# A change to a kernel

A Trainium2 kernel in raw Bass. Each change is traced through the code before it is run; then its result is given, and at the end why.

## The inputs

From the reference program:

~~~python
D_MODEL = 1024
BATCH = 1
SEQ = 256
DEPTH = 4
GRID_W = 64
CTX_LEN = 256
N_MIXERS = 3
N_A = (DEPTH + 2) // 3
N_B = (DEPTH + 1) // 3
N_C = DEPTH // 3
D_FF = 2816
FFN_CONV = 3
A_HEADS = 16
A_KV_HEADS = 4
A_HEAD_DIM = 64
A_WINDOW = 128
A_BLOCK = 128
ROPE_BASE = 10000.0
B_HEADS = 8
B_HEAD_DIM = 128
B_CONV = 3
B_CHUNK = 64
C_HEADS = 4
C_KEY_DIM = 128
C_VAL_DIM = 256
C_GATE_RANK = 16
C_GATE_TAU = 16.0
C_CHUNK = 64
NORM_EPS = 1e-5
DN_ALPHA = (2 * DEPTH) ** 0.25
DN_BETA = (8 * DEPTH) ** -0.25
kernel_name = 'hybrid_interleaved_swa_gdn_gla_prefix_dit'
~~~

The reference program's inputs, by name, type and shape:

~~~text
x: float32 [1, 256, 1024]
c: float32 [1, 1024]
ctx: float32 [1, 256, 1024]
c_ctx: float32 [1024]
ada_w: float32 [4, 1024, 6144]
ada_b: float32 [4, 6144]
ln_g: float32 [4, 2, 1024]
ln_b: float32 [4, 2, 1024]
ffn_w_up: float32 [4, 1024, 5632]
ffn_conv_w: float32 [4, 3, 2816]
ffn_conv_b: float32 [4, 2816]
ffn_w_down: float32 [4, 2816, 1024]
attn_w_qkv: float32 [2, 1024, 1536]
attn_sink: float32 [2, 16]
attn_w_o: float32 [2, 1024, 1024]
gdn_w_in: float32 [1, 1024, 4128]
gdn_conv_w: float32 [1, 3, 3072]
gdn_a_log: float32 [1, 2, 8]
gdn_dt_bias: float32 [1, 2, 8]
gdn_norm_w: float32 [1, 128]
gdn_w_o: float32 [1, 1024, 1024]
gla_w_in: float32 [1, 1024, 3104]
gla_w_gate2: float32 [1, 2, 16, 512]
gla_gate_b: float32 [1, 2, 512]
gla_norm_w: float32 [1, 256]
gla_w_o: float32 [1, 1024, 1024]
~~~

## The kernel

This version passes the check below. Parts that the changes do not touch are left out, as marked.

~~~python
from contextlib import ExitStack, contextmanager
import numpy as np
import concourse.bass as bass
from concourse import mybir
ALU = mybir.AluOpType
ACT = mybir.ActivationFunctionType
AX = mybir.AxisListType
F32 = mybir.dt.float32
F32R = mybir.dt.float32r
U8 = mybir.dt.uint8
P = 128
D = 1024
KT = D // P
CTX = 256
SEQ = 256
TOK = CTX + SEQ
TT = TOK // P
# ... lines 18 to 34 left out
A_SCALE = A_HD ** -0.5
GRID_W = 64
B_HEADS, B_HD = 8, 128
B_TAIL = 4 * B_HEADS
C_HEADS, C_KD, C_VD, C_RANK, C_TAU = 4, 128, 256, 16, 16.0
C_TAIL = 2 * C_RANK
C_K = C_HEADS * C_KD
# ... lines 42 to 45 left out
LNB = lambda l, w, t: 2 * P + 64 + (l * 2 + w) * KT + t
CONVW = lambda l, tap: 3 * P + (l * 3 + tap) * FT
CONVB = lambda l: 3 * P + DEPTH * 3 * FT + l * FT
CVEC = 3 * P + DEPTH * 4 * FT
GDNCW = lambda tap: 6 * P + tap * 24
GDNNW = 6 * P + 72
# ... lines 52 to 58 stand in the diff
K_COL = K_SIN + SEQ
K_SEL = K_COL + 4
K_N = K_SEL + 2
def constants():
    i = np.arange(P)
# ... lines 64 to 84 left out
    c[:, K_COS:K_COS + SEQ] = np.cos(ang).T[i % half]
    c[:, K_SIN:K_SIN + SEQ] = np.sin(ang).T[i % half]
    c[:, K_COL] = EPS / ALPHA ** 2
    c[:, K_COL + 1] = 1e-6
    c[:, K_COL + 2] = EPS
# ... lines 90 to 92 left out
    for n, b in enumerate(LEVELS):
# ... lines 94 to 97 left out
class Engine:
    def __init__(self, eng, own, gate):
        self.eng, self.own, self.gate = eng, own, gate
        self.at, self.turn = {}, None
    def skip(self, sem, n=1):
        k = sem.name
        self.at[k] = self.at.get(k, 0) + n
    def next(self, sem, n=1):
        self.skip(sem, n)
        v = self.at[sem.name]
        return v if self.turn is None else v + self.turn[0] * self.turn[1][sem.name]
    def step(self):
        self.skip(self.own)
        return 1
    def count(self):
        return self.next(self.own, 0)
    def stand(self):
        if self.turn is not None:
            self.eng.sem_inc(self.gate, 1)
# ... lines 117 to 119 left out
        before = dict(self.at)
# ... lines 121 to 128 left out
def build(nc, a, out):
    with ExitStack() as ctx:
        top = [nc.sbuf_base + (-nc.sbuf_base) % 64]
        def sb(name, shape, dt=F32, at=None):
            size = int(np.prod(shape[1:])) * (1 if dt == U8 else 4)
            if at is None:
                at = top[0]
                top[0] += (size + 63) // 64 * 64
            assert at + size <= nc.sbuf_usable_end, (name, at + size)
            return nc.alloc_sbuf_tensor_at(name, shape, dt, offset=at)
        sem = lambda n: ctx.enter_context(nc.semaphore(n))
        banks = ctx.enter_context(nc.psum_tensor("bank", [P, 8, 512], F32))
        bank = [banks[:, i, :] for i in range(8)]
        con = sb("con", [P, K_N])
        msk = sb("msk", [P, 2 * NL + 1, P], U8)
        vec = sb("vec", [P, ROWT * P])
# ... lines 145 to 153 left out
        U0 = top[0]
        u_hi = sb("u_hi", [P, KT, TOK], F32R)
        u_lo = sb("u_lo", [P, KT, TOK], F32R)
        ADA0 = top[0]
        ada_w = sb("ada_w", [P, 2, UNIT])
        ada_0 = sb("ada_0", [P, ADA_SLOTS, UNIT], at=U0)
# ... lines 160 to 169 stand in the diff
        AR0 = top[0]
        K4 = 2048
        xin = sb("xin", [P, TT, D], at=AR0)
        rows = sb("rows", [P, ROWT, P], at=AR0 + TT * D * 4)
        msk_f = sb("msk_f", [P, 2 * NL + 1, P], at=AR0 + (TT * D + ROWT * P) * 4)
# ... lines 175 to 187 left out
        bq = sb("bq", [P, B_HEADS, TOK], at=AR0)
        bk = sb("bk", [P, B_HEADS, TOK], at=AR0 + 8 * K4)
        bv = sb("bv", [P, TT, B_HEADS, P], at=AR0 + 16 * K4)
        bo = sb("bo", [P, B_HEADS, TOK], at=AR0 + 24 * K4)
        bg = sb("bg", [P, B_HEADS, TOK], at=ADA0)
        bS = sb("bS", [P, 2, B_HEADS, P], at=LN0)
# ... lines 194 to 196 left out
        H2 = 2 * B_HEADS
# ... lines 198 to 201 left out
        bt = [[sb(f"b{n}{d}", [P, 4, P], at=U0 + (7 * d + i) * K4) for i, n in enumerate(("D", "E", "AT", "NL", "T", "TT", "A"))]
              for d in range(2)]
        cq = sb("cq", [P, C_HEADS, TOK], at=AR0)
        ck = sb("ck", [P, C_HEADS, TOK], at=AR0 + 4 * K4)
# ... lines 206 to 209 left out
        cqe = sb("cqe", [P, C_HEADS, TOK], at=U0)
        cqf = sb("cqf", [P, 2, TOK], at=U0 + 4 * K4)
        ckf = sb("ckf", [P, 2, TOK], at=U0 + 6 * K4)
        co = sb("co", [P, KT, TOK], at=U0 + 8 * K4)
        cg = sb("cg", [P, KT, TOK], at=ADA0)
        cS = sb("cS", [P, C_HEADS, C_VD], at=LN0)
# ... lines 216 to 222 left out
        cel = sb("cel", [P, C_HEADS, TT], at=LN0 + 6 * K4 + 1536)
# ... lines 224 to 241 left out
        r_ready = sem("residual_ready")
        mean_ready = sem("mean_ready")
        c_ready = sem("centred_ready")
        sq_ready = sem("square_ready")
# ... lines 246 to 251 stand in the diff
        x_ready = sem("x_ready")
        conv_c = sem("conv_centre_ready")
        conv_done = sem("conv_done")
        silu_done = sem("silu_done")
# ... lines 256 to 265 left out
        ss_ready = sem("head_sums_ready")
        rt_ready = sem("head_roots_ready")
# ... lines 268 to 294 left out
        ty_ready = sem("solved_ready")
        vn_ready = sem("new_values_ready")
        kdm_ready = sem("decayed_keys_ready")
        od_ready = sem("outputs_ready")
# ... lines 299 to 305 stand in the diff
        low_copied = sem("ranks_copied")
        low_t = sem("ranks_transposed")
        low_ready = sem("ranks_ready")
        lg_ready = sem("logits_ready")
# ... lines 310 to 323 left out
        own = {e: sem(f"{e}_step") for e in ("sp", "act", "pe", "dve", "pool")}
# ... lines 325 to 337 left out
        oh_ready = sem("o_hi_ready")
        o_ready = sem("o_ready")
        sink_loaded = sem("sink_loaded")
        sink_ready = sem("sink_ready")
        KIND = ["attn", "gdn", "gla", "attn"]
# ... lines 343 to 346 left out
        ident = con[:, K_ID:K_ID + P]
        ones = con[:, K_ONE:K_ONE + P]
        meanw = con[:, K_MEAN:K_MEAN + P]
# ... lines 350 to 354 left out
        def _(eng):
# ... lines 356 to 370 left out
            eng.dma_start(con[:], a["consts"]).then_inc(s_con, 16)
            eng.dma_start(sink[:].rearrange("p a b -> p (a b)"),
                          a["attn_sink"].rearrange("(o s) h -> o (s h)", o=1).to_broadcast([P, 2 * A_HEADS])).then_inc(s_con, 16)
            for n, w in enumerate((a["gdn_a_log"], a["gdn_dt_bias"])):
                eng.dma_start(gdp[:, n, :], w.rearrange("o d h -> o (d h)").to_broadcast([P, 2 * B_HEADS])).then_inc(s_con, 16)
# ... lines 376 to 449 left out
        def _(eng):
# ... lines 451 to 467 left out
            def new_x(l, w):
                for t in range(KT):
                    eng.wait_ge(uhi_ready, pool.next(uhi_ready))
                    T = toks(l)
# ... lines 472 to 494 left out
            def linear_attention():
                for d in range(2):
                    for n in range(C_HEADS * (NL + 2)):
# ... lines 498 to 507 left out
                        F = cF[:, n % 2, :]
# ... lines 509 to 541 left out
        def _(eng):
            act = Engine(eng, own["act"], gates["act"])
            def make_u(l_aff, w, l):
                S = toks(l)
                for t in range(KT):
# ... lines 547 to 551 left out
                    for s in seqs(l):
                        eng.activation(u32[:, t % 2, half(s)], x[:, t, half(s)], ACT.Identity,
                                                bias=aff[:, l_aff, 2 * w + 1, t, s:s + 1],
                                                scale=aff[:, l_aff, 2 * w, t, s:s + 1]).then_inc(act.own, act.step())
# ... lines 556 to 558 left out
            def attention(l):
                slot, T = l // 3, toks(l)
                qts = range(T.start // P, TT)
                for n in range(5):
                    eng.wait_ge(w_done, act.next(w_done, 4))
                    for m in range(2):
                        b = bank[(n % 2) * 2 + m]
                        dst, S = (aq[:, 2 * n + m, T], T) if n < 4 else (ak[:, m, :], slice(0, TOK))
# ... lines 567 to 569 left out
                for gi in range(A_KV):
                    for r in (0, 64):
                        ins = eng.activation(akd[r:r + 64, gi, :], ak[64 * (gi % 2):64 * (gi % 2) + 64, gi // 2, :], ACT.Copy)
# ... lines 573 to 577 left out
                for i in range(len(pairs) + 4):
                    if i < len(pairs):
                        NK = keys(pairs[i][1]) * P
# ... lines 581 to 583 left out
                        for m in range(2):
                            ins = eng.activation(ap_[:, i % 3, m, 0:NK], bank[2 * (i % 2) + m][:, 0:NK], ACT.Exp, scale=A_SCALE,
                                                 bias=ast[:, 1, i % 4, m:m + 1], accum_out=ast[:, 3, i % 4, m:m + 1])
                        ins.then_inc(exp_done, 1)
                    if 0 <= i - 2 < len(pairs):
                        j = i - 2
                        NK = keys(pairs[j][1]) * P
# ... lines 591 to 603 left out
            def delta_net():
                tail_hi()
                for n in range(13):
                    if n < 12:
# ... lines 608 to 610 left out
                        for m in range(2):
                            j = 2 * n + m
                            eng.activation(bc[:, m, :], bank[(n % 2) * 2 + m][:], ACT.Identity,
                                           scale=vec[:, GDNCW(1) + j:GDNCW(1) + j + 1]).then_inc(conv_c, 1)
                        for m in range(2):
# ... lines 616 to 618 left out
                            ins = eng.activation(dst, bc[:, m, :], ACT.Silu)
# ... lines 620 to 627 left out
                    if n < 8:
                        eng.wait_ge(act.own, act.count())
                        for m in range(2):
                            j = 2 * n + m
                            eng.activation(bsq[:, m, :], (bq, bk)[j // 8][:, j % 8, :], ACT.Square).then_inc(sq_h, 1)
                for n in range(4):
                    eng.wait_ge(w_done, act.next(w_done, 4))
                    for m in range(2):
                        eng.activation(bg[:, 2 * n + m, :], bank[(n % 2) * 2 + m][:], ACT.Silu).then_inc(gate_done, 1)
                eng.wait_ge(sm_a, act.next(sm_a))
                eng.activation(b_e[:], b_ax[:], ACT.Exp, scale=-1.0).then_inc(act.own, act.step())
                eng.activation(gdp[:, 0, :], gdp[:, 0, :], ACT.Exp).then_inc(act.own, act.step())
                eng.wait_ge(act.own, act.count())
                eng.activation(b_ln[:], b_e[:], ACT.Ln, bias=1.0).then_inc(act.own, act.step())
                eng.activation(b_beta[:], b_beta[:], ACT.Sigmoid).then_inc(sm_b, 1)
                eng.wait_ge(sm_a, act.next(sm_a, 2))
                eng.activation(b_negc[:], b_ngc[:], ACT.Exp, scale=-1.0).then_inc(act.own, act.step())
                eng.activation(b_kd[:], b_kd[:], ACT.Exp).then_inc(act.own, act.step())
                eng.activation(b_egl[:], bank[5][:, 64:128].rearrange("p (t h) -> p t h", t=TT), ACT.Exp).then_inc(sm_b, 1)
                def identities(d):
                    eye = ident.unsqueeze(1).to_broadcast([P, 4, P])
                    eng.activation(bt[d][4][:], eye, ACT.Copy).then_inc(act.own, act.step())
                    eng.activation(bt[d][5][:], eye, ACT.Copy).then_inc(eye_ready, 1)
# ... lines 651 to 653 left out
                for s in range(TT):
                    for hg in range(2):
# ... lines 656 to 664 left out
                        for lv in range(1, NL):
                            for d in range(2):
                                eng.wait_ge(a_ready, act.next(a_ready))
                                eng.activation(bt[d][6][:].rearrange("p a b -> p (a b)"), bank[3 * d][:], ACT.Copy).then_inc(am_ready, 1)
# ... lines 669 to 673 left out
            def linear_attention():
                eng.wait_ge(tail_loaded, act.next(tail_loaded, 16))
                eng.activation(tw_hi[:], ctw[:], ACT.Copy).then_inc(tail_h, 1)
                for n in range(8):
                    eng.wait_ge(w_done, act.next(w_done, 4))
                    for m in range(2):
                        b = bank[(n % 2) * 2 + m]
                        if n < 2:
                            ins = eng.activation(cq[:, 2 * n + m, :], b[:], ACT.Copy, scale=C_KD ** -0.5)
                        elif n < 4:
                            ins = eng.activation(ck[:, 2 * n - 4 + m, :], b[:], ACT.Copy)
                        else:
                            ins = eng.activation(cg[:, 2 * n - 8 + m, :], b[:], ACT.Silu)
                        ins.then_inc(q_copied, 1)
                act.skip(w_done, 16)
                for i in range(8):
# ... lines 690 to 694 left out
                    eng.wait_ge(act.own, act.count())
                    eng.activation(r, r, ACT.Exp, scale=-1.0).then_inc(act.own, act.step())
                    eng.wait_ge(act.own, act.count())
                    eng.activation(r, r, ACT.Ln, bias=1.0).then_inc(l1_ready, 1)
                eng.wait_ge(la_ready, act.next(la_ready, 3))
                for d in range(2):
                    for n in range(C_HEADS * (NL + 2)):
                        h, v = divmod(n, NL + 2)
                        B, F = cb[:, h % 2, :], cF[:, n % 2, :]
                        if v == 0:
                            eng.wait_ge(cum_ready, act.next(cum_ready))
                            if (d, h) > (0, 1):
                                eng.wait_ge(act.own, act.count())
                            eng.activation(B, bank[2 + h % 2][:], ACT.Copy, scale=1.0 / C_TAU).then_inc(cb_ready, 1)
                            eng.wait_ge(cb_ready, act.next(cb_ready))
                            end = B.rearrange("p (t n) -> p t n", t=TT)[:, :, (P - 1) * (1 - d)]
                            if h == 0 and d == 1:
                                eng.wait_ge(s_done, act.next(s_done, 2 * TT))
                                eng.wait_ge(st_upd, act.next(st_upd, 2 * TT))
                            eng.activation(cel[:, h, :], end, ACT.Exp).then_inc(el_ready, 1)
                        eng.wait_ge(dx_ready, act.next(dx_ready))
                        eng.activation(F, B if v == 0 else F, ACT.Exp).then_inc(f_ready, 1)
                        if v == 0:
                            eng.wait_ge(f_ready, act.next(f_ready))
                        else:
# ... lines 720 to 742 stand in the diff
                S = toks(l)
                for t in range(KT):
                    eng.wait_ge(c_ready, act.next(c_ready))
                    if t >= 4:
                        eng.wait_ge(sq_used, act.next(sq_used))
                    eng.activation(sq[:, t % 4, S], x[:, t, S], ACT.Square).then_inc(sq_ready, 1)
                act.skip(sq_used, 3)
# ... lines 750 to 756 stand in the diff
                           ACT.Silu).then_inc(st_ready, 1)
            eng.wait_ge(mod_ready, act.next(mod_ready))
            make_u(0, 0, 0)
            for l in range(LAYERS):
                T = toks(l)
                if KIND[l] == "attn":
# ... lines 763 to 773 stand in the diff
                    if l == 0:
                        eng.wait_ge(ada_done, act.next(ada_done, ADA_UNITS))
                    load_ada(l + 1, 0, 0)
                    load_ada(l + 1, 1, 0)
# ... lines 778 to 785 left out
                def up_pair(i, load):
# ... lines 787 to 790 left out
                    for m in range(2):
                        f = i * 2 + m
                        eng.activation(cv[:, m, T], bank[m][:, T], ACT.Identity,
                                       bias=vec[:, bass.ds(f + CONVB(l), 1)],
                                       scale=vec[:, bass.ds(f + CONVW(l, 1), 1)]).then_inc(conv_c, 1)
# ... lines 796 to 799 left out
                    for m in range(2):
                        eng.wait_ge(conv_done, act.next(conv_done))
                        act.stand()
                        eng.activation(cv[:, m, T], cv[:, m, T], ACT.Silu).then_inc(silu_done, 1)
# ... lines 804 to 807 left out
                    act.skip(w_done, 4)
# ... lines 809 to 816 left out
                def g_hi(slot, gf, wait):
# ... lines 818 to 820 left out
                    eng.activation(gs_hi[:, slot, T], gf, ACT.Copy).then_inc(gs_h, 1)
# ... lines 822 to 836 left out
        def _(eng):
            pe = Engine(eng, own["pe"], gates["pe"])
            ada_n = [0]
            def column_unit(hi, lo, banks, T, first=None):
                for q in range(4):
                    eng.wait_ge(w_split, pe.next(w_split))
                    pe.stand()
                    for k in (2 * q, 2 * q + 1):
                        if first:
                            first(k)
                        for m in range(2):
                            c = (k % 2) * 256 + m * P
                            for n, (w, v) in enumerate(((w_hi, lo), (w_lo, hi), (w_hi, hi))):
                                mm = eng.matmul(bank[banks[m]][:, T], w[:, q, c:c + P], v[:, k, T],
                                                start=(k == 0 and n == 0), stop=(k == KT - 1 and n == 2))
                    mm.then_inc(w_done, 1)
# ... lines 853 to 862 left out
            def attention(l):
                slot, T = l // 3, toks(l)
                qts = range(T.start // P, TT)
                def rotate(t, src):
                    if t >= 2:
                        eng.wait_ge(rot_used, pe.next(rot_used))
                    eng.matmul(bank[4 + t % 2][:, 0:SEQ], con[:, K_ROT:K_ROT + P], src, start=True, stop=True).then_inc(rot_ready, 1)
                for n in range(5):
                    column_unit(u_hi, u_lo, (0, 1) if n % 2 == 0 else (2, 3), T if n < 4 else slice(0, TOK),
                                first=u_tile if n == 0 else None)
# ... lines 873 to 884 left out
                for i in range(len(pairs) + 4):
                    if i < len(pairs):
                        t, qt = pairs[i]
                        NK = keys(qt) * P
# ... lines 889 to 903 left out
                    if 0 <= i - 2 < len(pairs):
                        j = i - 2
                        eng.wait_ge(p_ready, pe.next(p_ready))
                        for m in range(2):
                            for kt in range(keys(pairs[j][1])):
                                mm = eng.transpose(bank[4 + m][:, kt * P:(kt + 1) * P], ap_[:, j % 3, m, kt * P:(kt + 1) * P], ident)
                        mm.then_inc(pt_ready, 1)
                    if i % 2 == 0 and 0 <= i - 4 < len(pairs):
                        if i >= 6:
                            eng.wait_ge(o_ready, pe.next(o_ready))
# ... lines 914 to 932 left out
                eng.wait_ge(o_ready, pe.next(o_ready))
                pe.skip(rot_used, 2)
                pe.skip(exp_done, 2)
            def tail_unit():
                eng.wait_ge(tail_ready, pe.next(tail_ready))
                for t in range(TT):
                    for k in range(KT):
                        for n, (w, v) in enumerate(((tw_hi, u_lo), (tw_lo, u_hi), (tw_hi, u_hi))):
                            mm = eng.matmul(bank[6][:, t * 32:(t + 1) * 32], v[:, k, t * P:(t + 1) * P], w[:, k, :],
# ... lines 942 to 955 stand in the diff
                        eng.wait_ge(q_copied, pe.next(q_copied, 2))
                    column_unit(u_hi, u_lo, (0, 1) if n % 2 == 0 else (2, 3), slice(0, TOK), first=u_tile if n == 0 else None)
                eng.wait_ge(q_copied, pe.next(q_copied, 4))
                tail_unit()
                token_unit((0, 1, 2, 3))
                eng.wait_ge(low_copied, pe.next(low_copied))
                for t in range(TT):
                    mm = eng.transpose(bank[7][0:C_TAIL, t * P:(t + 1) * P], clt[:, t * C_TAIL:(t + 1) * C_TAIL], ident)
# ... lines 964 to 979 left out
                def cumulate(d, h):
# ... lines 981 to 983 left out
                    for t in range(TT):
                        mm = eng.matmul(bank[2 + h % 2][:, t * P:(t + 1) * P], cla[:, t, d * C_K + h * C_KD:d * C_K + (h + 1) * C_KD],
                                        con[:, k:k + P], start=True, stop=True)
                    mm.then_inc(cum_ready, 1)
                cumulate(0, 0)
                for d in range(2):
                    for n in range(C_HEADS * (NL + 2)):
# ... lines 991 to 1010 left out
                    for s in range(TT):
                        tl = s if d == 0 else s ^ 1
                        tk = slice(tl * P, (tl + 1) * P)
                        for hp in range(2):
                            if (d, s) != (0, 0):
                                eng.wait_ge(st_upd, pe.next(st_upd))
# ... lines 1017 to 1028 left out
                eng.wait_ge(st_upd, pe.next(st_upd, 2))
# ... lines 1030 to 1032 left out
            def delta_net():
                for n in range(16 + 2):
# ... lines 1035 to 1040 left out
                    if 1 <= n <= 8:
                        for m in range(2):
                            if n >= 2:
                                eng.wait_ge(rt_ready, pe.next(rt_ready))
# ... lines 1045 to 1147 left out
                eng.wait_ge(st_upd, pe.next(st_upd, 2))
# ... lines 1149 to 1155 left out
            def ada_turn(n, b=6):
                eng.wait_ge(ada_copied, pe.next(ada_copied))
                pe.stand()
                for m in range(4):
                    j = n * 4 + m
                    dst = bank[b][:, j * 2:j * 2 + 2] if isinstance(n, int) else bank[b][:, bass.ds(j * 2, 2)]
                    mm = eng.matmul(dst, arow[:, m * P:(m + 1) * P], con[:, K_SEL:K_SEL + 2], start=True, stop=True)
                mm.then_inc(ada_turned, 1)
            def mean_sum(l, w, t):
                eng.wait_ge(r_ready, pe.next(r_ready))
                S = toks(l)
                mm = eng.matmul(bank[STAT[w][0]][:, S], meanw, x[:, t, S], start=(t == 0), stop=(t == KT - 1))
                if t == KT - 1:
# ... lines 1169 to 1179 stand in the diff
                    eng.wait_ge(u_ready, pe.next(u_ready))
            seen = set()
            eng.wait_ge(s_con, pe.next(s_con, 16 * 18))
            for t in range(ROWT):
                R = ROWS[t]
                eng.transpose(bank[t][:, 0:R], rows[0:R, t, :], ident[0:R, 0:R]).then_inc(rows_t, 1)
            eng.wait_ge(s_in, pe.next(s_in, 32))
            for t in range(KT):
                if t < ROWT:
                    eng.wait_ge(vec_ready, pe.next(vec_ready))
                for j in range(TT):
                    mm = eng.transpose(bank[t][:, j * P:(j + 1) * P], xin[:, j, t * P:(t + 1) * P], ident)
# ... lines 1192 to 1199 left out
            for l in range(LAYERS):
                T = toks(l)
                seen.clear()
                if KIND[l] == "attn":
                    attention(l)
# ... lines 1205 to 1220 stand in the diff
                seen.clear()
                more = l + 1 < LAYERS
                if l == 0:
                    eng.wait_ge(mod_ready, pe.next(mod_ready))
                if more:
                    for n in range(2):
                        ada_unit(n, ada_w, n, ada_loaded[n])
                def up_pair(i, first=None):
                    column_unit(u_hi, u_lo, (0, 1), T, first=first)
# ... lines 1230 to 1234 left out
                    column_unit(u_hi, u_lo, (2, 3), T)
# ... lines 1236 to 1249 left out
                pe.skip(g_done, -2)
# ... lines 1251 to 1279 left out
        def _(eng):
# ... lines 1281 to 1284 left out
            def modulation(l, parts=range(6), add=True):
                if add:
                    J = slice(parts[0] * KT, (parts[-1] + 1) * KT)
                    mod_add(l, J.start, J.stop, bank[6][:, 2 * J.start:2 * J.stop]).then_inc(dve.own, dve.step())
                    eng.wait_ge(dve.own, dve.count())
                part = lambda n: mod[:, l, n * KT:(n + 1) * KT, :]
                for w in range(2):
                    scale, shift = (aff[:, l, 2 * w + k] for k in (0, 1))
# ... lines 1293 to 1296 left out
                    eng.tensor_scalar(scale, part(3 * w + 1), 1.0, None, ALU.add).then_inc(dve.own, dve.step())
# ... lines 1298 to 1302 left out
                    bias = vec[:, LNB(pl, pw, 0):LNB(pl, pw, 0) + KT].unsqueeze(2).to_broadcast([P, KT, 2])
                    eng.wait_ge(dve.own, dve.count())
                    eng.tensor_tensor(shift, scale, bias, ALU.mult).then_inc(dve.own, dve.step())
                    eng.wait_ge(dve.own, dve.count())
                    eng.tensor_tensor(shift, shift, part(3 * w), ALU.add).then_inc(dve.own, dve.step())
                    eng.tensor_tensor(scale, scale, gain, ALU.mult).then_inc(dve.own, dve.step())
                eng.wait_ge(dve.own, dve.count())
                eng.sem_inc(mod_ready, 1)
            def u_low(l, t):
                S = toks(l)
                eng.wait_ge(uhi_ready, dve.next(uhi_ready))
                eng.tensor_tensor(u_lo[:, t, S], u32[:, t % 2, S], u_hi[:, t, S].bitcast(F32), ALU.subtract).then_inc(u_ready, 1)
            def residual(l, w, t, b):
                for s in seqs(l):
                    ins = eng.scalar_tensor_tensor(x[:, t, half(s)], bank[b][:, half(s)], gat[:, l, w, t, s:s + 1],
# ... lines 1318 to 1327 left out
            def attention(l):
                slot, T = l // 3, toks(l)
# ... lines 1330 to 1344 left out
                for i in range(len(pairs) + 5):
                    if i >= 6 and i % 2 == 0:
                        e = (i - 6) // 2
                        t, q = pairs[2 * e]
                        S = slice(q * P, (q + 2) * P)
# ... lines 1350 to 1361 left out
                    if 0 <= i - 1 < len(pairs):
                        j = i - 1
                        es, total, rec = (ast[:, k, j % 4, :] for k in (2, 3, 4))
                        NK = keys(pairs[j][1]) * P
# ... lines 1366 to 1370 left out
                        for m in range(2):
                            pj = ap_[:, j % 3, m, 0:NK]
                            ins = eng.tensor_scalar(pj, pj, ast[:, 4, j % 4, m:m + 1], None, ALU.mult)
# ... lines 1374 to 1392 left out
            def delta_net():
# ... lines 1394 to 1440 left out
                for s in range(TT):
                    for hg in range(2):
# ... lines 1443 to 1454 left out
                        for d in range(2):
# ... lines 1456 to 1459 left out
                            for b in range(4):
                                c = d * B_HEADS + hg * 4 + b
                                ins = eng.scalar_tensor_tensor(NLm[:, b, :], NLm[:, b, :], b_nbeta[:, tl, c:c + 1],
# ... lines 1463 to 1485 left out
                        for d in range(2):
# ... lines 1487 to 1489 left out
                            for b in range(4):
                                h = hg * 4 + b
                                c = d * B_HEADS + h
                                ins = eng.scalar_tensor_tensor(Am[:, b, :], bank[3 * d][:, b * P:(b + 1) * P], b_negc[:, tl, c:c + 1],
# ... lines 1494 to 1508 left out
                        for d in range(2):
# ... lines 1510 to 1517 left out
                            for b in range(4):
                                h = hg * 4 + b
                                c = d * B_HEADS + h
                                ins = eng.scalar_tensor_tensor(bS[:, d, h, :], bS[:, d, h, :], b_egl[:, tl, c:c + 1],
                                                               bank[3 * d + 2][:, b * P:(b + 1) * P], ALU.mult, ALU.add)
                            ins.then_inc(st_upd, 1)
# ... lines 1524 to 1526 left out
            def linear_attention():
# ... lines 1528 to 1547 left out
                for d in range(2):
                    eng.memset(cS[:], 0.0).then_inc(dve.own, dve.step())
                    for n in range(stages + 2):
                        if n < stages:
                            h, v = divmod(n, NL + 2)
                            B, F = cb[:, h % 2, :], cF[:, n % 2, :]
# ... lines 1554 to 1557 left out
                            if v == 0:
                                eng.wait_ge(cb_ready, dve.next(cb_ready))
                                eng.sem_inc(dx_ready, 1)
                            elif v == 1:
                                q = lambda t: t.rearrange("p (t n) -> p t n", t=TT)
                                c = (P - 1) * (1 - d)
                                eng.tensor_tensor(q(F), q(B)[:, :, c:c + 1].to_broadcast([P, TT, P]), q(B), ALU.subtract).then_inc(dx_ready, 1)
                            else:
# ... lines 1566 to 1569 left out
                                eng.tensor_tensor(part(F, 1 - d), part(B, 1 - d), ref, ALU.subtract).then_inc(dve.own, dve.step())
                                eng.tensor_tensor(part(F, d), ref, part(B, d), ALU.subtract).then_inc(dx_ready, 1)
                        if n >= 2:
# ... lines 1573 to 1576 left out
                            if v == 0:
                                ins = eng.tensor_tensor(dst, src, ident.unsqueeze(1).to_broadcast([P, TT, P]), ALU.mult)
                            elif v == 1:
                                ins = eng.tensor_copy(ckl[:, h], src)
                            else:
                                lv = NL + 1 - v
                                eng.wait_ge(lv_used, dve.next(lv_used, 0))
                                m = msk[:, (NL if d else 0) + lv, :].unsqueeze(1).to_broadcast([P, TT, P])
                                ins = eng.copy_predicated(dst, m, src)
                            ins.then_inc(lv_used, 1)
                            dve.skip(lv_used)
                    eng.wait_ge(el_ready, dve.next(el_ready, C_HEADS))
                    for s in range(TT):
                        tl = s if d == 0 else s ^ 1
                        for hp in range(2):
                            dst = co[:, 4 * hp:4 * hp + 4, tl * P:(tl + 1) * P]
# ... lines 1593 to 1599 left out
                            for j in range(2):
                                h = 2 * hp + j
                                ins = eng.scalar_tensor_tensor(cS[:, h, :], cS[:, h, :], cel[:, h, tl:tl + 1],
                                                               bank[6 + hp][:, j * C_VD:(j + 1) * C_VD], ALU.mult, ALU.add)
                            ins.then_inc(st_upd, 1)
                    dve.skip(st_upd, 2 * TT)
                    eng.wait_ge(st_upd, dve.next(st_upd, 0))
                eng.wait_ge(qf_ready, dve.next(qf_ready, 2))
# ... lines 1608 to 1626 stand in the diff
                            eng.tensor_tensor(u_lo[:, t, :], o[:, t, :], u_hi[:, t, :].bitcast(F32), ALU.subtract).then_inc(o_ready, 1)
            def norm(l, w, final=False):
                S = toks(l)
                mean = bank[STAT[w][0]][:, S]
# ... lines 1631 to 1642 stand in the diff
                    if t >= 1 and not final:
                        u_low(l, t - 1)
            eng.memset(sT[:], 0.0).then_inc(st_zero, 1)
            eng.wait_ge(s_con, dve.next(s_con, 16 * 18))
            eng.tensor_copy(msk[:], msk_f[:]).then_inc(dve.own, dve.step())
            eng.tensor_scalar(nsink[:], sink[:], -1.0, None, ALU.mult).then_inc(dve.own, dve.step())
            eng.sem_inc(g_done, 2)
            for t in range(ROWT):
                eng.wait_ge(rows_t, dve.next(rows_t))
                eng.tensor_copy(vec[:, t * P:t * P + ROWS[t]], bank[t][:, 0:ROWS[t]]).then_inc(vec_ready, 1)
# ... lines 1653 to 1660 left out
            for t in range(KT + 1):
                if t < KT:
                    eng.sem_inc(xh_ready, 1)
                if t >= 1:
                    u_low(0, t - 1)
            for l in range(LAYERS):
                T = toks(l)
                if KIND[l] == "attn":
                    attention(l)
                if l == 0:
                    dve.skip(ada_turned)
                    modulation(0, range(2, 6), False)
                if KIND[l] == "gdn":
                    delta_net()
                    head_finish(bo, bg, [(h,) for h in range(B_HEADS)], GDNNW)
                if KIND[l] == "gla":
                    linear_attention()
                    head_finish(co, cg, [(2 * h, 2 * h + 1) for h in range(C_HEADS)], GLANW)
# ... lines 1679 to 1690 left out
                with dve.loop(FT // 2, per) as i:
                    for m in range(2):
# ... lines 1693 to 1696 left out
                        S = seqs(l)
# ... lines 1698 to 1700 left out
                        eng.wait_ge(dve.own, dve.count())
# ... lines 1702 to 1706 left out
                    for m in range(2):
                        eng.wait_ge(silu_done, dve.next(silu_done))
                        dve.stand()
                        eng.tensor_tensor(g[:, bass.ds(i * 2 + m, 1), T].rearrange("p a n -> p (a n)"), cv[:, m, T],
                                          bank[2 + m][:, T], ALU.mult).then_inc(g_done, 1)
# ... lines 1712 to 1719 left out
                def g_lo(slot, gf):
                    eng.wait_ge(gs_h, dve.next(gs_h))
                    dve.stand()
                    eng.tensor_tensor(gs_lo[:, slot, T], gf, gs_hi[:, slot, T].bitcast(F32), ALU.subtract).then_inc(gs_ready, 1)
# ... lines 1724 to 1735 left out
            S = slice(CTX, TOK)
# ... lines 1737 to 1762 left out
~~~

## The check

Each version is built for the chip and then run in the instruction-level simulator with its race detector on. The run must end, and the outputs must be finite and agree with the reference within bounds. A version can fail by a data race, a semaphore race, a deadlock, NaN or inf, wrong values, a read of memory that it has not written, or a refusal by the build. The simulator fills memory that was never written with NaN and refuses most reads of bytes that still belong to an earlier tile.

## Change 1, to the kernel above

~~~diff
--- before.py
+++ after.py
@@ -52,7 +52,7 @@
 GLANW = 6 * P + 73
 ROWT = 7
 ROWS = (96, 96, 128, 128, 128, 112, 75)
-STAT = ((4, 5), (0, 1))
+STAT = ((4, 5, 4), (0, 1, 7))
 K_ID, K_ONE, K_MEAN, K_TRI, K_TRIB, K_STR, K_STRB, K_ROT, K_AM = [P * i for i in range(9)]
 K_COS = K_AM + 2 * P
 K_SIN = K_COS + SEQ
@@ -160,10 +160,11 @@
         LN0 = top[0]
         sq = sb("sq", [P, 4, TOK])
         u32 = sb("u32", [P, 2, TOK])
-        rstd = sb("rstd", [P, TOK])
         sink = sb("sink", [P, 2, A_HEADS])
         nsink = sb("nsink", [P, 2, A_HEADS])
         warm = sb("warm", [P, 1])
+        rcol = sb("rcol", [P, TT])
+        hcol = sb("hcol", [P, B_HEADS * TT])
         gdp = sb("gdp", [P, 2, 2 * B_HEADS])
         tw_hi = sb("tail_hi", [P, KT, B_TAIL], F32R)
         tw_lo = sb("tail_lo", [P, KT, B_TAIL], F32R)
@@ -246,6 +247,7 @@
         sq_used = sem("square_used")
         var_ready = sem("variance_ready")
         std_ready = sem("deviation_ready")
+        rstd_ready = sem("inverse_deviation_rows_ready")
         xh_ready = sem("normed_ready")
         uhi_ready = sem("u_hi_ready")
         u_ready = sem("u_ready")
@@ -299,7 +301,12 @@
         s_done = sem("state_product_ready")
         bo_ready = sem("outputs_copied")
         st_upd = sem("states_updated")
-        og_ready = sem("head_normed_by_root")
+        hs_ready = sem("finish_squares_ready")
+        hs_used = sem("finish_squares_summed")
+        hr_ready = sem("head_factors_ready")
+        rb_ready = sem("head_factor_rows_ready")
+        og_ready = sem("head_gated")
+        dev_ready = sem("inverse_deviation_ready")
         og2_ready = sem("gated_output_ready")
         w2_zero = sem("gate_weights_cleared")
         w2_loaded = sem("gate_weights_loaded")
@@ -720,23 +727,20 @@
                             act.skip(f_ready)
                 eng.wait_ge(s_done, act.next(s_done, 2 * TT))
                 eng.wait_ge(st_upd, act.next(st_upd, 2 * TT))
-            def head_finish(o, gate, heads, dim):
-                for i in range(len(heads) + 2):
-                    if 0 <= i - 1 < len(heads):
-                        j = i - 1
-                        if j >= 2:
-                            eng.wait_ge(og_ready, act.next(og_ready))
-                        eng.wait_ge(ss_ready, act.next(ss_ready))
-                        eng.activation(sq[:, j % 2, :], bank[4 + j % 2][:], ACT.Sqrt, bias=con[:, K_COL + 2:K_COL + 3],
-                                       scale=1.0 / dim).then_inc(rt_ready, 1)
-                    if i < len(heads):
-                        for m, t in enumerate(heads[i]):
-                            eng.activation(sq[:, 2 + m, :], o[:, t, :], ACT.Square).then_inc(sq_ready, 1)
-                    if i - 2 >= 0:
-                        for t in heads[i - 2]:
-                            eng.wait_ge(og2_ready, act.next(og2_ready))
-                            eng.activation(u_hi[:, t, :], o[:, t, :], ACT.Copy).then_inc(oh_ready, 1)
-                eng.wait_ge(og_ready, act.next(og_ready, 2))
+            def head_finish(o, heads, dim):
+                tiles = [t for h in heads for t in h]
+                for i, t in enumerate(tiles):
+                    if i >= 4:
+                        eng.wait_ge(hs_used, act.next(hs_used))
+                    eng.activation(sq[:, i % 4, :], o[:, t, :], ACT.Square).then_inc(hs_ready, 1)
+                act.skip(hs_used, 4)
+                eng.wait_ge(ss_ready, act.next(ss_ready))
+                n = len(heads) * TT
+                eng.activation(hcol[:, 0:n], bank[5][:, 0:n], ACT.Sqrt, bias=con[:, K_COL + 2:K_COL + 3],
+                               scale=1.0 / dim).then_inc(rt_ready, 1)
+                for t in tiles:
+                    eng.wait_ge(og2_ready, act.next(og2_ready))
+                    eng.activation(u_hi[:, t, :], o[:, t, :], ACT.Copy).then_inc(oh_ready, 1)
             def load_ada(l, slot, c):
                 eng.dma_start(k4(ada_w[:, slot, :]), ada_half(l, slot, bass.ds(c, ADA_N))).then_inc(ada_loaded[slot], 16)
             def norm_stats(l, w):
@@ -750,7 +754,8 @@
                 eng.wait_ge(act.own, act.count())
                 eng.activation(warm[:], con[:, K_COL:K_COL + 1], ACT.Sqrt).then_inc(act.own, act.step())
                 eng.wait_ge(var_ready, act.next(var_ready))
-                eng.activation(rstd[:, S], bank[STAT[w][1]][:, S], ACT.Sqrt, bias=con[:, K_COL:K_COL + 1]).then_inc(std_ready, 1)
+                B = slice(S.start // P, TT)
+                eng.activation(rcol[:, B], bank[STAT[w][1]][:, B], ACT.Sqrt, bias=con[:, K_COL:K_COL + 1]).then_inc(std_ready, 1)
             eng.wait_ge(vec_ready, act.next(vec_ready, ROWT))
             eng.wait_ge(st_zero, act.next(st_zero))
             eng.activation(sT[:, :, 0:2].rearrange("p k s -> p s k"), vec[:, CVEC:CVEC + 16].rearrange("p (s k) -> p s k", s=2),
@@ -763,11 +768,11 @@
                     attention(l)
                 if KIND[l] == "gdn":
                     delta_net()
-                    head_finish(bo, bg, [(h,) for h in range(B_HEADS)], B_HD)
+                    head_finish(bo, [(h,) for h in range(B_HEADS)], B_HD)
                 if KIND[l] == "gla":
                     act.skip(st_upd, 16)
                     linear_attention()
-                    head_finish(co, cg, [(2 * h, 2 * h + 1) for h in range(C_HEADS)], C_VD)
+                    head_finish(co, [(2 * h, 2 * h + 1) for h in range(C_HEADS)], C_VD)
                 act.skip(w_done, 16)
                 more = l + 1 < LAYERS
                 if more:
@@ -942,14 +947,31 @@
                                             start=(k == 0 and n == 0), stop=(k == KT - 1 and n == 2))
                 mm.then_inc(tail_done, 1)
             def head_finish(heads):
-                for i, tiles in enumerate(heads):
-                    if i >= 2:
-                        eng.wait_ge(rt_ready, pe.next(rt_ready))
-                    for m, t in enumerate(tiles):
-                        eng.wait_ge(sq_ready, pe.next(sq_ready))
-                        mm = eng.matmul(bank[4 + i % 2][:], ones, sq[:, 2 + m, :], start=(m == 0), stop=(m == len(tiles) - 1))
-                    mm.then_inc(ss_ready, 1)
-                eng.wait_ge(rt_ready, pe.next(rt_ready, 2))
+                i = 0
+                for n, tiles in enumerate(heads):
+                    for m in range(len(tiles)):
+                        eng.wait_ge(hs_ready, pe.next(hs_ready))
+                        for b in range(TT):
+                            mm = eng.matmul(bank[5][:, n * TT + b:n * TT + b + 1], sq[:, i % 4, b * P:(b + 1) * P], ones[:, 0:1],
+                                            start=(m == 0 and b == 0), stop=(m == len(tiles) - 1 and b == TT - 1))
+                        mm.then_inc(hs_used, 1)
+                        i += 1
+                eng.wait_ge(hs_used, pe.next(hs_used, i))
+                eng.sem_inc(ss_ready, 1)
+                eng.wait_ge(hr_ready, pe.next(hr_ready))
+                for n in range(4):
+                    factor_rows(n)
+            def factor_rows(n):
+                for b in range(TT):
+                    mm = eng.matmul(bank[4 + n % 4][:, b * P:(b + 1) * P], hcol[:, n * TT + b:n * TT + b + 1].to_broadcast([P, P]), ident,
+                                    start=True, stop=True)
+                mm.then_inc(rb_ready, 1)
+            def o_tile(heads):
+                def first(k):
+                    eng.wait_ge(o_ready, pe.next(o_ready))
+                    if 4 + k < heads:
+                        factor_rows(4 + k)
+                return first
             def linear_attention():
                 for n in range(8):
                     if n >= 2:
@@ -1169,11 +1191,18 @@
                     mm.then_inc(mean_ready, 1)
             def variance_sums(l, w):
                 S = toks(l)
-                var = bank[STAT[w][1]][:, S]
+                blocks = range(S.start // P, TT)
                 for t in range(KT):
                     eng.wait_ge(sq_ready, pe.next(sq_ready))
-                    mm = eng.matmul(var, meanw, sq[:, t % 4, S], start=(t == 0), stop=(t == KT - 1))
+                    for b in blocks:
+                        mm = eng.matmul(bank[STAT[w][1]][:, b:b + 1], sq[:, t % 4, b * P:(b + 1) * P], meanw[:, 0:1],
+                                        start=(t == 0 and b == blocks[0]), stop=(t == KT - 1 and b == TT - 1))
                     mm.then_inc(var_ready if t == KT - 1 else sq_used, 1)
+                eng.wait_ge(dev_ready, pe.next(dev_ready))
+                for b in blocks:
+                    mm = eng.matmul(bank[STAT[w][2]][:, b * P:(b + 1) * P], rcol[:, b:b + 1].to_broadcast([P, P]), ident,
+                                    start=True, stop=True)
+                mm.then_inc(rstd_ready, 1)
             def u_tile(k):
                 if k not in seen:
                     seen.add(k)
@@ -1205,16 +1234,15 @@
                 if KIND[l] == "gdn":
                     delta_net()
                     head_finish([(h,) for h in range(B_HEADS)])
-                    eng.wait_ge(o_ready, pe.next(o_ready, B_HEADS))
                 if KIND[l] == "gla":
                     linear_attention()
                     head_finish([(2 * h, 2 * h + 1) for h in range(C_HEADS)])
-                    eng.wait_ge(o_ready, pe.next(o_ready, KT))
                 for n in range(4):
                     if n >= 2:
                         mean_sum(l, 0, 2 * n - 4)
                         mean_sum(l, 0, 2 * n - 3)
-                    column_unit(u_hi, u_lo, (0, 1) if n % 2 == 0 else (2, 3), T)
+                    column_unit(u_hi, u_lo, (0, 1) if n % 2 == 0 else (2, 3), T,
+                                first=o_tile(B_HEADS if KIND[l] == "gdn" else C_HEADS) if n == 0 and KIND[l] != "attn" else None)
                 for t in range(4, KT):
                     mean_sum(l, 0, t)
                 variance_sums(l, 0)
@@ -1608,19 +1636,20 @@
                 eng.wait_ge(kf_ready, dve.next(kf_ready, 2))
                 eng.wait_ge(bo_ready, dve.next(bo_ready, 16))
             def head_finish(o, gate, heads, nw):
+                for h in heads:
+                    for m, t in enumerate(h):
+                        eng.wait_ge(hs_ready, dve.next(hs_ready))
+                        eng.scalar_tensor_tensor(o[:, t, :], o[:, t, :], vec[:, nw + m:nw + m + 1], gate[:, t, :],
+                                                 ALU.mult, ALU.mult).then_inc(og_ready, 1)
+                n = len(heads) * TT
+                eng.wait_ge(rt_ready, dve.next(rt_ready))
+                eng.reciprocal(hcol[:, 0:n], hcol[:, 0:n]).then_inc(hr_ready, 1)
+                eng.wait_ge(og_ready, dve.next(og_ready, KT))
                 for i in range(len(heads) + 1):
                     if i < len(heads):
-                        r = sq[:, i % 2, :]
-                        eng.wait_ge(rt_ready, dve.next(rt_ready))
-                        eng.reciprocal(r, r).then_inc(dve.own, dve.step())
-                        eng.wait_ge(dve.own, dve.count())
-                        for m, t in enumerate(heads[i]):
-                            ins = eng.scalar_tensor_tensor(o[:, t, :], o[:, t, :], vec[:, nw + m:nw + m + 1], r, ALU.mult, ALU.mult)
-                            if m == len(heads[i]) - 1:
-                                ins.then_inc(og_ready, 1)
-                        eng.wait_ge(og_ready, dve.next(og_ready))
-                        for m, t in enumerate(heads[i]):
-                            eng.tensor_tensor(o[:, t, :], o[:, t, :], gate[:, t, :], ALU.mult).then_inc(og2_ready, 1)
+                        eng.wait_ge(rb_ready, dve.next(rb_ready))
+                        for t in heads[i]:
+                            eng.tensor_tensor(o[:, t, :], o[:, t, :], bank[4 + i % 4][:], ALU.mult).then_inc(og2_ready, 1)
                     if i >= 1:
                         for t in heads[i - 1]:
                             eng.wait_ge(oh_ready, dve.next(oh_ready))
@@ -1631,12 +1660,14 @@
                 eng.wait_ge(mean_ready, dve.next(mean_ready))
                 for t in range(KT):
                     eng.tensor_tensor(x[:, t, S], x[:, t, S], mean, ALU.subtract).then_inc(c_ready, 1)
+                B = slice(S.start // P, TT)
                 eng.wait_ge(std_ready, dve.next(std_ready))
-                eng.reciprocal(rstd[:, S], rstd[:, S]).then_inc(dve.own, dve.step())
-                eng.wait_ge(dve.own, dve.count())
+                eng.reciprocal(rcol[:, B], rcol[:, B]).then_inc(dev_ready, 1)
+                rstd = bank[STAT[w][2]][:, S]
+                eng.wait_ge(rstd_ready, dve.next(rstd_ready))
                 for t in range(KT + 1):
                     if t < KT:
-                        ins = eng.tensor_tensor(x[:, t, S], x[:, t, S], rstd[:, S], ALU.mult)
+                        ins = eng.tensor_tensor(x[:, t, S], x[:, t, S], rstd, ALU.mult)
                         ins.then_inc(own["dve"] if final else xh_ready, 1)
                         if final:
                             dve.skip(own["dve"])
~~~

### Trace

1. Diff inventory.
- `STAT` gains a third bank: 4 for w=0, 7 for w=1.
- `rstd` (2048 bytes) is removed from SBUF. `rcol` (16 bytes, padded to 64) and `hcol` (128 bytes) come in after `warm`.
- New semaphores are `rstd_ready, hs_ready, hs_used, hr_ready, rb_ready, dev_ready`; `og_ready` is renamed inside.
- ACT `head_finish`: squares go to `sq[:, i % 4]`, with one Sqrt from bank 5 into `hcol`.
- ACT `norm_stats`: Sqrt into `rcol`.
- PE `head_finish`: column sums in bank 5, factor rows in banks 4-7, and `o_tile` in the first projection unit.
- PE `variance_sums`: columns in `STAT[w][1]`, rows in `STAT[w][2]`.
- PE main: `o_ready` waits move into `first`.
- DVE `head_finish` and `norm`: gating first, reciprocal on columns, multiply from PSUM.

2. Do the column sums accumulate correctly? For a GDN head, b=0 has `start=(m == 0 and b == 0)`. That clears bank 5's written-bits and leaves the data, as the Trainium skill's PSUM page says. Columns b=1..3 then find clear bits and overwrite. For a GLA head, m=1 finds the four bits set and adds. The next head's start clears bits only, so earlier columns keep their finished sums. `variance_sums` starts at `t == 0 and b == blocks[0]` and adds for t=1..7. The sums hold.

3. Shapes. `sq[:, i % 4, b * P:(b + 1) * P]` as stationary and `ones[:, 0:1]` as moving give out[token, 0], 128x1. `rcol[:, b:b + 1].to_broadcast([P, P])` against `ident` gives every row m the value rcol[n]. Operands are F32 in SBUF and the output is fp32 in PSUM. Each DVE multiply has one PSUM input. These are legal.

4. Semaphore counts in `head_finish` (8 tiles). ACT waits `hs_used` at i=4..7 for 1..4, then skips 4, making 8. PE increments 8 and waits `pe.next(hs_used, i)` with i=8. `hs_ready` gets 8 and is waited 8 times by PE and by DVE. `ss_ready`, `rt_ready` and `hr_ready` move by one. PE no longer counts `rt_ready` here, but its printed use is in `delta_net`, which runs once and earlier. The GLA pass repeats from 8. The counts balance.

5. Does `o_tile` deadlock? GDN starts with rows for heads 0..3 in banks 4..7. DVE at i=1 finishes u_lo for head 0, so `o_ready` is 1; PE's k=0 passes and issues `factor_rows(4)` into bank 4, whose reader (head 0) precedes that `o_ready`. DVE at i=4 needs the fifth `rb_ready`, which k=0 supplies. k=3 needs `o_ready` 4, given at i=4, and issues head 7 rows. k=7 needs `o_ready` 8, given at i=8. No cycle.

6. Norm banks. For w=0, rows overwrite bank 4, which held the mean. The mean's readers raise `c_ready`, which feeds `sq_ready`, `var_ready`, `std_ready`, then `dev_ready`, on which PE waits. This order closes the reuse. For w=1, bank 7's other users lie partly in left-out lines.

7. Who else owns `sq`'s bytes? `sq` is 4 x 2048 bytes at LN0, and `bS = sb("bS", [P, 2, B_HEADS, P], at=LN0)` is 8192 bytes at the same place. Slot 0 is bS d=0 heads 0-3, slot 1 is d=0 heads 4-7, slot 2 is d=1 heads 0-3, slot 3 is d=1 heads 4-7. Before the change, GDN heads had one tile each, so Square wrote only `sq[:, 2 + m]` with m=0, slot 2. Slots 0 and 1 were written by Sqrt after `ss_ready`, and PE reaches that only after `eng.wait_ge(st_upd, pe.next(st_upd, 2))` closing its `delta_net`. Slot 3 was never written there.

8. After the change ACT writes slots 0, 1, 2, 3 for i=0..3 with no wait, since `if i >= 4` guards the first one. DVE's last GDN trip is s=3, hg=1: `eng.scalar_tensor_tensor(bS[:, d, h, :], bS[:, d, h, :], ...` for h=4..7, first d=0 (slot 1), then d=1 (slot 3), followed by `ins.then_inc(st_upd, 1)`. Is ACT ordered after it? `st_upd` gets 4 x 2 x 2 = 16 increments in GDN. ACT's main loop has `act.skip(st_upd, 16)` before `linear_attention()`, so ACT consumed none of these in GDN. The end of ACT's `delta_net` is left out; it must order the bo reads, but the printed count says it does not do so by `st_upd`. A wait on the outputs alone would not cover the state update's own completion.

9. The GLA instance: `cS` is 4 x 256 x 4 = 4096 bytes, slots 0 and 1. ACT's `linear_attention` ends with `eng.wait_ge(st_upd, act.next(st_upd, 2 * TT))`, covering the last updates. That reuse is closed; the GDN one has no such line in view.

10. Effect of removing `rstd`. `cel` stays at `LN0 + 6 * K4 + 1536`. Offsets from LN0+6*K4 used to be `rstd`'s 0..2047. Now `sink` is 0-127, `nsink` 128-255, `warm` 256-319, `rcol` 320-383, `hcol` 384-511, `gdp` 512-639, `tail_hi` 640-1663. So `cel` (1536-1599) lies in `tail_hi`. ACT writes `cel` after `la_ready`, and the tail projection that reads `tw_hi` feeds that chain, so this overlap appears ordered. Any left-out buffer at offsets 0..1535 would now lie over `sink`, `nsink`, `warm`, `rcol`, `hcol`, `gdp` or `tail_hi`; the declarations are not printed. This is a second danger, of wrong values.

11. The in-place gating: DVE waits `hs_ready` per tile before overwriting `o[:, t, :]`, so ACT's read is finished. The `hcol` reciprocal follows `rt_ready`, and PE follows `hr_ready`. Closed.

12. Weighing. Arithmetic, counts and the new PE order hold. The leading fault is in layer 1: ACT's early squares in slots 1 and 3 share bytes with DVE's last `bS` updates, and the `st_upd` wait that guarded the old Sqrt writes sits only on PE. The layout shift ranks second since its lines are hidden. The forecast is a data race, with some doubt from the left-out end of ACT's `delta_net`.

Verdict before the run: it fails with a data race (chance of passing: 24 in 100).

### Result

The version failed with a data race.

~~~text
RaceCondition: Single-core race (core 0)
WRITE(sq_65) without proper synchronization with prior op WRITE(bS_96) which is DVE instruction #1110, but this WRITE is only synchronized with DVE instructions through #1108.
Prior Instruction I-17788 : DVE TensorScalarPtr wait:S[state_product_ready]>=15 out=[dt.float32@bS_96_set+512:[[2048, 128], [1, 128]]] in=[dt.float32@bS_96_set+512:[[2048, 128], [1, 128]], dt.float32@bsm10_110_set+52:[[64, 128], [1, 1]], dt.float32@bank_set+1024:[[4096, 128], [1, 128]]] op0=AluOpType.mult reverse0=False op1=AluOpType.add reverse1=False apply_transpose=False is_tensor_scalar_addr=False is_scalar_tensor_tensor=True is_tensor_tensor_scan=False negate_second_output=False 
Current Instruction I-3598 : ACT Activation out=[dt.float32@sq_65_set+512:[[2048, 128], [1, 512]]] in=[dt.float32@bo_94_set+512:[[4096, 128], [1, 512]], 0, 1, 0] func=ActivationFunctionType.Square  update:S[finish_squares_ready]++1
~~~

## Trying a fix

Step 8 found it: `sq_65_set+512` is slot 1, squared from `bo_94_set+512`, and `bS_96_set+512` is d=0, head 4. DVE #1110 updates it after `state_product_ready` 15; ACT is ordered only through #1108. ACT needs the full GDN count of `st_upd` first.

~~~diff
--- before.py
+++ after.py
@@ -769,7 +769,7 @@
                 if KIND[l] == "gdn":
                     delta_net()
+                    eng.wait_ge(st_upd, act.next(st_upd, 16))
                     head_finish(bo, [(h,) for h in range(B_HEADS)], B_HD)
                 if KIND[l] == "gla":
-                    act.skip(st_upd, 16)
                     linear_attention()
                     head_finish(co, [(2 * h, 2 * h + 1) for h in range(C_HEADS)], C_VD)
~~~

The wait for 16 follows every `bS` update, both d=0 and d=1 of the last trip, before the first square. It takes over the 16 that ACT skipped, so the GLA waits keep their values. DVE's updates need nothing from ACT's `head_finish`, so no cycle arises. The remaining risk is a second fault: the shifted layout under left-out GLA buffers, or bank 7's other users. Both rest on hidden lines, so a pass is likely but not sure. Chance of passing: 69 in 100.

The patched version stopped with an error in the simulator.

~~~text
RuntimeError: an output partially overlaps an input of the same instruction, and the engine reads and writes as it goes rather than reading the whole input first, so it would read bytes it has already written. Use disjoint tensors, an exact alias, or a layout whose writes trail its reads.
~~~

### A second try, on top of the first

The first fault is gone: the race on `sq_65` and `bS_96` is no longer reported, and another fault that it hid now shows. The message names no instruction; it forbids an output that partly overlaps its input. With `rstd` removed, later buffers moved down 1856 bytes, while overlays fixed from `LN0` stayed. From `LN0 + 6 * K4`, `gdp` is now 512-639 and `tail_hi` 640-1663, below `cel` at 1536. The likely instruction is `eng.activation(tw_hi[:], ctw[:], ACT.Copy)`: the left-out `ctw` needs 8 x 32 x 4 = 1024 bytes and likely lay in `rstd`'s old span. The change's deletion of `rstd` set this off. A repair has to reserve those 2048 bytes again. Putting `rcol` and `hcol` behind `cel` inside them restores every later offset and the old total, where moving hidden overlays is impossible.

~~~diff
--- before.py
+++ after.py
@@ -161,9 +161,10 @@
         sq = sb("sq", [P, 4, TOK])
         u32 = sb("u32", [P, 2, TOK])
+        rcol = sb("rcol", [P, TT], at=top[0] + 1600)
+        hcol = sb("hcol", [P, B_HEADS * TT], at=top[0] + 1664)
+        top[0] += TOK * 4
         sink = sb("sink", [P, 2, A_HEADS])
         nsink = sb("nsink", [P, 2, A_HEADS])
         warm = sb("warm", [P, 1])
-        rcol = sb("rcol", [P, TT])
-        hcol = sb("hcol", [P, B_HEADS * TT])
         gdp = sb("gdp", [P, 2, 2 * B_HEADS])
         tw_hi = sb("tail_hi", [P, KT, B_TAIL], F32R)
~~~

`sink`, `gdp`, `tail_hi` and everything later return to the offsets of the passing kernel, and the total equals the old one. `rcol` takes 1600-1615 and `hcol` 1664-1791, past `cel`'s 1599. A hidden overlay there would already have been ordered against `rstd`, and DVE waits `rstd_ready` after PE's last read of `rcol`. What stays open is the GLA pass and bank 7 in the w=1 norms after it, neither yet shown clean. A pass is more likely than not. Chance of passing: 77 in 100.

The patched version passed the check.

The run confirms both parts together: the `st_upd` wait and the reserved span cure the faults. The placing of `rcol` and `hcol` was not tested alone, `ctw`'s place and the order of hidden overlays were guesses, and the version was not run on a chip. `sink`, `nsink` and `warm` had moved 2048 bytes, not "1856 bytes"; `tail_hi` spans `cel`, not "below `cel`". An order held against `rstd`, which the printed code uses only in the norm, does not cover `hcol`, which is used in `head_finish`. A repair also does not have to reserve all 2048 bytes; that was the choice that needed no hidden line. Given up: early squares over the last updates, and 1856 bytes saved.

## Why change 1 failed

Two engines that touch the same bytes, at least one of them writing, need a semaphore or a chain of semaphores between them; the rule comes from the Trainium skill's architecture page. Before the change, GDN squares went to slot 2, which the last trip (hg=1) does not update, and slots 0 and 1 were written by Sqrt after `head_finish`'s own `ss_ready`, which PE raises only after its own closing `st_upd` wait. On a chip the unguarded squares could also be overwritten before they are summed; not run.

The second fault has its own rule, as the message puts it: an instruction's output may coincide exactly with its input, be disjoint from it, or overlap it in a layout whose writes trail its reads; in the partial overlap refused here the engine would read bytes that it has already written. That rule comes from the simulator's message. Before the change, `rstd`'s 2048 bytes kept `tail_hi` clear of `cel`, and likely of left-out overlays at fixed distances from `LN0`. Which instruction met the overlap is not printed; the `tw_hi` copy is likely.

The trace in hindsight. The forecast was right. Step 8 decided it: ACT's squares had no wait on the 16 `st_upd` increments, which ACT skipped instead of awaiting. Step 8 left the end of ACT's `delta_net` open; the race message settles that nothing there reaches the update. Step 10 held too: it named the layout shift as a second danger, though of wrong values. Once the race was mended, the simulator refused a partial overlap instead. The patched version reserves the 2048 bytes with `top[0] += TOK * 4` and passed. The left-out declarations are still not shown, so the overlay that was met remains likely, not certain.

To carry over. When a change moves writes into a scratch buffer that shares its address with another tile, list the last accesses of that tile slot by slot, and find a wait on the writing engine itself, or a chain into it, that covers each one. When a change removes a buffer, also check every overlay placed at a fixed distance from the same base, because the buffers after it move and the overlays do not.
